# A change to a kernel

A Trainium2 kernel in raw Bass. Each change is traced through the code before it is run; then its result is given, and at the end why.

## The inputs

From the reference program:

~~~python
D_MODEL = 1024
BATCH = 1
SEQ = 512
DEPTH = 1
MIX_DIM = D_MODEL
RWKV_HEADS = 8
RWKV_HEAD_DIM = 64
RWKV_DIM = RWKV_HEADS * RWKV_HEAD_DIM
LORA_W = 64
LORA_A = 64
LORA_G = 128
DIFF_HEADS = 4
DIFF_HEAD_DIM = 64
DIFF_DIM = DIFF_HEADS * 2 * DIFF_HEAD_DIM
RWKV_COLS = 3 * RWKV_DIM + LORA_W + LORA_A + LORA_G
DIFF_COLS = 3 * DIFF_DIM
IN_COLS = RWKV_COLS + DIFF_COLS
Q_BLOCK = 128
D_FF = 2816
CONV_WIDTH = 3
DECAY_SCALE = math.exp(-0.5)
RWKV_LN_EPS = 64e-5
NORM_EPS = 1e-6
SUBLN_EPS = 1e-5
NEG_INF = -1e30
D_CONV = D_MODEL // 2
D_POOL = D_MODEL // 2
D_SC = D_MODEL // 2
CONV_A_K = 31
SC_K = 3
POOL_WINDOWS = (2, 4, 8, 16)
N_POOL_GROUPS = len(POOL_WINDOWS)
POOL_GROUP_DIM = D_POOL // N_POOL_GROUPS
POOL_OUT_DIM = D_MODEL // N_POOL_GROUPS
MAX_WINDOW = max(POOL_WINDOWS)
N_BRANCH = 3
PROJ_SPLITS = (D_CONV, 2 * D_CONV, 2 * D_CONV + D_POOL, 2 * D_CONV + D_POOL + D_SC,
               2 * D_CONV + D_POOL + 2 * D_SC, 2 * D_CONV + D_POOL + 3 * D_SC)
def setup_inputs(seed=0):
    out = dict(first_inputs(seed))
    for name, value in second_inputs(seed + 1).items():
        if name != "x":
            out[name + "_2"] = value
    return out
def setup_inputs(seed=0):
    import zlib
    import numpy as np
    out = dict(_drawn_inputs(seed))
    spreads = {}
    factors = {'k_k': 6.963,
     'ln_x_b': 4.177,
     'lambda_q1': 5.401,
     'conv_b': 2.723,
     'norm_mix_g_2': 3.634,
     'conv_a_b_2': 21.926,
     'ln_a_g_2': 34.076,
     'ln_a_b_2': 30.727,
     'pool_scale_2': 7.391,
     'norm_x_g_2': 8.0,
     'norm_mem_g_2': 8.0,
     'norm_ffn_g_2': 4.288,
     'b_rg_2': 29.867,
     'b_re_2': 49.485,
     'norm_f_g_2': 7.901}
    for name, (base, spread) in spreads.items():
        noise = np.random.default_rng([zlib.crc32(name.encode()), seed]).standard_normal(out[name].shape)
        drawn = base * np.exp(spread * noise) if base else spread * noise
        out[name] = __import__('jax').numpy.asarray(drawn.astype(out[name].dtype))
    for name, factor in factors.items():
        out[name] = (out[name] * factor).astype(out[name].dtype)
    return out
~~~

## The kernel

This version passes the check below. Parts that the changes do not touch are left out, as marked.

~~~python
import math
from contextlib import ExitStack
import concourse.bass as bass
from concourse import mybir
F32 = mybir.dt.float32
F32R = mybir.dt.float32r
ALU = mybir.AluOpType
ACT = mybir.ActivationFunctionType
AX = mybir.AxisListType
P = 128
D = 1024
S = 512
KT = D // P
TT = S // P
HD = 64
NCH = S // HD
# ... lines 17 to 19 left out
DECAY_SCALE = math.exp(-0.5)
LAM_INIT = 0.8 - 0.6 * math.exp(-0.3 * 0)
# ... lines 22 to 49 left out
PCOLS = [("ln_attn_pre", 8), ("mu", 14), ("w_decay0", 4), ("w_iclr0", 4), ("k_k", 4), ("k_a", 4), ("r_k", 4),
# ... lines 51 to 54 left out
CCOLS = [("ident", P), ("ones", P), ("blk", P), ("eps", 8), ("alibi", S), ("mask_nr", 2 * HD), ("mask_lv", LEVELS * HD),
         ("reset", S), ("spare", S), ("id64", HD), ("invcnt", 4 * POOL_PAD), ("rank", 4),
# ... lines 57 to 68 stand in the diff
        out[name] = (at, w)
        at += w
# ... lines 71 to 73 left out
def build(nc, xT, memT, wstream, params, consts, lora, poolw, normf, out):
    with ExitStack() as ctx:
# ... lines 76 to 79 left out
        def at(name, shape, offset, dt=F32):
# ... lines 81 to 98 left out
        sml = sb("sml", [64])
        rs, sd = sml[:, 0:4], sml[:, 4:8]
        lam_d, lam_e, lam_n, g08 = sml[:, 8:10], sml[:, 10:12], sml[:, 12:13], sml[:, 13:14]
        kn = sml[:, 32:40].rearrange("p (t h) -> p t h", h=2)
        vn = sml[:, 40:48].rearrange("p (t h) -> p t h", h=2)
        hn = sml[:, 48:52]
        mx = sml[:, 16:20]
        nmx = sml[:, 20:24]
        den = sml[:, 24:28]
        rden = sml[:, 28:32]
# ... lines 109 to 115 left out
        K = at("K", [4, S], ar + 8 * KB)
# ... lines 117 to 121 left out
        QT = at("QT", [4, S], ar + 40 * KB)
        KD = at("KD", [4, S], xt_off)
        DV = at("DV", [TT, S], xt_off + 8 * KB)
        SC = at("SC", [2, 2, S], ar + 48 * KB)
        SQO = sq
        ring = top_of["raw"] + 16 * KB
        AT = at("AT", [TT, S], ring + 40 * KB)
        Wt = [at("Wr", [8, S], top_of["raw"]), at("Wx", [8, S], x_off)]
        AR = at("AR", [TT, 2, P], x_off + 16 * KB)
        BT = at("BT", [S], x_off + 20 * KB)
        KH = at("KH", [S], x_off + 22 * KB)
# ... lines 133 to 145 left out
        GTt = [at(f"GT{i}", [NCH, HD], wo[i] + 10 * KB) for i in range(2)]
        STt = [at(f"ST{i}", [NCH, HD], wo[i] + 8 * KB) for i in range(2)]
        HSt = [at(f"HS{i}", [NCH, HD], wo[i] + 14 * KB) for i in range(2)]
# ... lines 149 to 216 left out
        mb = ctx.enter_context(nc.psum_tensor("mb", [P, 4, S], F32))
        def cs(name, a=0, b=None):
            o, w = CO[name]
            return cst[:, o + a:o + (w if b is None else b)]
# ... lines 221 to 223 left out
        ident, ones, blk = cs("ident"), cs("ones"), cs("blk")
# ... lines 225 to 229 left out
        acc_ready, evac, ev_used = sem("acc_ready"), sem("evac"), sem("ev_used")
# ... lines 231 to 234 left out
        names = ("lam_dot lora_act at_sc at_mx at_e at_p at_t at_te at_o at_sq at_ss at_sd at_done rk_up rk_upg "
                 "rk_sig rk_g rk_kk rk_cum rk_ksq rk_kss rk_kmx rk_ksd rk_exp rk_hat rk_bsum rk_bonus rk_tok "
# ... lines 237 to 244 left out
        def in_beats(main, side, pairs=4):
            for ct in range(pairs):
                for beat in BEATS:
                    if beat in main:
                        main[beat](ct)
                    for name in SIDE.get(beat, ()):
# ... lines 251 to 271 left out
            return (mb if hh else acc)[:, x if hh else 2 + x, :]
        def turn_bank(hh):
# ... lines 274 to 279 stand in the diff
            first = CO["alibi"][0]
            sp.dma_start(par[:, :], params).then_inc(in_par, 16)
# ... lines 282 to 362 left out
        def _(pe):
            mm = nc.tensor.matmul
            def mm3(out_, a, b, start, stop):
                mm(out_, a[0], b[0], start=start, stop=False)
                mm(out_, a[0], b[1], start=False, stop=False)
                return mm(out_, a[1], b[0], start=False, stop=stop)
# ... lines 369 to 397 left out
            def norm_sums(r, nt=TT):
                pe.wait_ge(sq_used, KT * (r + 1))
                for t in range(nt):
                    last = mm(mb[:, 0, t:t + 1], sqa[:, t * P:(t + 1) * P], ones[:, 0:1], start=True, stop=True)
                last.then_inc(st_sum, 1)
            def norm_spread(r, nt=TT):
                pe.wait_ge(rs_ready, NARROW[r])
                for t in range(nt):
                    last = mm(mb[:, 1, t * P:(t + 1) * P], rs[:, t:t + 1].to_broadcast([P, P]), ident,
# ... lines 407 to 411 left out
            def raw_blocks(name, r):
                for b in range(2):
                    n, t = B0[name] + b, T0[name] + 2 * b
                    begin_block(n, t)
                    for k in range(KT):
# ... lines 417 to 423 left out
                        if b == 0 and r in SUMMED:
                            pe.wait_ge(sq_ready, KT * r + k + 1)
                            mm(mb[:, 0, :], ones, sq[:, k % 2, :], start=(k == 0),
                               stop=(k == KT - 1)).then_inc(sq_used, 1)
                        elif b == 0 and k == KT - 1:
                            pe.wait_ge(sq_used, KT * (r + 1))
                            mm(mb[:, 0, :], ones, sqa[:, :], start=True, stop=True).then_inc(st_sum, 1)
            def pair_sums(dst, src):
                for t in range(TT):
                    last = mm(dst[:, 2 * t:2 * t + 2], src[:, t * P:(t + 1) * P],
                              blk.rearrange("p (h c) -> p h c", h=2)[:, :, 0], start=True, stop=True)
                return last
            def pair_spread(dst, src):
                for t in range(TT):
                    for hh in range(2):
                        last = mm(dst[HD * hh:HD * hh + HD, t * P:(t + 1) * P],
                                  src[:, t, hh:hh + 1].to_broadcast([P, HD]), ident, start=True, stop=True)
                return last
            def keys(ct):
                if ct < 4:
                    pe.wait_ge(s["rk_ksq"], ct + 1)
                    pair_sums(mb[:, 1, 8:16], Wt[ct % 2][:, 5, :]).then_inc(s["rk_kss"], 1)
# ... lines 446 to 457 left out
            def scores(u):
                h, i = divmod(u, TT)
# ... lines 460 to 477 stand in the diff
                for j in range(TT):
                    last = mm(mb[:, 3, j * P:S], DV[:, j, h * P:(h + 1) * P], AT[:, j, j * P:S],
                              start=(j == 0), stop=(j == TT - 1))
                last.then_inc(s["at_o"], 1)
            def head_sums(h):
                pe.wait_ge(s["at_sq"], h + 1)
                for t in range(TT):
                    last = mm(mb[:, 2, t:t + 1], SQO[:, 0, t * P:(t + 1) * P], ones[:, 0:1], start=True, stop=True)
                last.then_inc(s["at_ss"], 1)
            def head_spread(h):
                pe.wait_ge(s["at_rr"], h + 1)
                for t in range(TT):
                    last = mm(mb[:, 2, t * P:(t + 1) * P], hn[:, t:t + 1].to_broadcast([P, P]), ident,
                              start=True, stop=True)
                last.then_inc(s["at_sp"], 1)
            def up(ct):
# ... lines 494 to 503 left out
                mm(bank(0, 1), lor[0:64, 0, c], LO[0:64, :], start=True, stop=True)
                mm(bank(1, 1), lor[64:128, 0, c], LO[64:128, :], start=True, stop=True).then_inc(s["rk_up"], 1)
            def up_gate(ct):
                if ct < 4:
                    pe.wait_ge(s["rk_sig"], ct + 1)
                    mm(bank(0, 1), lor[:, 1, ct * P:(ct + 1) * P], GLO[:, :], start=True,
# ... lines 510 to 513 left out
            def turned_in(ct, i, a):
                if i:
                    pe.wait_ge(s["rk_toke"], 4 * ct + i)
                for t in range(TT):
                    last = nc.tensor.transpose(acc[:, 3, t * P:(t + 1) * P], a(t), ident)
                last.then_inc(s["rk_tok"], 1)
            def bonus(ct):
                pe.wait_ge(s["rk_toke"], 4 * ct + 4)
                mm(acc[:, 3, :], blk, Wt[ct % 2][:, 3, :], start=True, stop=True).then_inc(s["rk_bsum"], 1)
            def products(hh, x, left):
                ps = hp(hh)
                for t in range(TT):
                    for c in range(2):
                        o = t * P + HD * c
                        last = mm(bank(hh, x)[hp(c), t * P:(t + 1) * P].rearrange("p (a j) -> p a j", a=2),
# ... lines 529 to 535 stand in the diff
                    ps = hp(hh)
                    for t in range(TT):
                        for c in range(2):
                            o = t * P + HD * c
                            last = mm(turn_bank(hh)[hp(c), t * HD:(t + 1) * HD], AR[ps, t, 0, hp(c)],
# ... lines 541 to 544 left out
            def ak(ct):
                if ct:
# ... lines 547 to 552 stand in the diff
                    products(hh, 1, KH).then_inc(s["rk_ak"], 1)
            def by_halves(out_, left, right):
                for t in range(TT):
                    for c in range(2):
                        last = mm(out_[hp(c), t * HD:(t + 1) * HD], left(hp(c), t), right(hp(c), t),
                                  start=True, stop=True)
                return last
            def turn_t(hh):
                by_halves(turn_bank(hh), lambda p, t: Tm[p, hh, t, :],
                          lambda p, t: ident[p, p]).then_inc(s["rk_tt"], 1)
            def level(l):
                def run(ct):
                    for hh in range(2):
                        pe.wait_ge(s["rk_tm"], 6 * ct * 2 + 2 * (l - 1) + hh + 1)
# ... lines 567 to 572 stand in the diff
                        by_halves(bank(hh, 0), lambda p, t: TTm[p, hh, t, :],
                                  lambda p, t: Qm[p, hh, t, :]).then_inc(s["rk_t"], 1)
# ... lines 575 to 582 left out
                        turned_in(ct, 1, lambda t: V[:, ct, t * P:(t + 1) * P])
                    elif l == 3:
# ... lines 585 to 591 stand in the diff
                    else:
                        bonus(ct)
# ... lines 594 to 603 left out
            def wu(ct):
                for hh in range(2):
                    pe.wait_ge(s["rk_tte"], 12 * ct + 10 + hh + 1)
                    pe.wait_ge(s["rk_xe"], 2 * ct + hh + 1)
                    for t in range(TT):
                        for c in range(2):
                            last = mm(bank(hh, 0)[hp(c), t * P:(t + 1) * P], TTm[hp(c), hh, t, :],
                                      AXb[hp(c), t, hh].rearrange("p a b -> p (a b)"), start=True, stop=True)
                    last.then_inc(s["rk_wu"], 1)
            def gh(ct):
                for hh in range(2):
                    ps = hp(hh)
                    pe.wait_ge(s["rk_wue"], 2 * ct + hh + 1)
                    for c in range(NCH):
                        t, cp = c // 2, hp(c % 2)
                        g, h = slice(t * HD, (t + 1) * HD), slice(256 + t * HD, 256 + (t + 1) * HD)
                        mm(acc[ps, c % 2, g], WU[cp, hh, t, 0:HD], Btok[cp, t, ps], start=True, stop=True)
# ... lines 621 to 626 stand in the diff
                        for hh in range(2):
                            last = mm(bank(c, 1)[hp(hh), t * HD:(t + 1) * HD], WU[hp(c), hh, t, 0:HD],
                                      NR[hp(c), hh, t, 1, :], start=True, stop=True)
                    last.then_inc(s["rk_z"], 1)
            def y1(ct):
                for t in range(TT):
                    for c in range(2):
                        for hh in range(2):
                            o = acc[hp(hh), c, t * HD:(t + 1) * HD]
                            mm(o, WU[hp(c), hh, t, HD:P], NR[hp(c), hh, t, 1, :], start=True, stop=False)
                            last = mm(o, Vtok[hp(c), t, hp(hh)], AKRK[hp(c), hh, t, 1, :], start=False,
                                      stop=True)
                last.then_inc(s["rk_y1"], 1)
            def enter(c):
                def run(ct):
# ... lines 642 to 644 left out
                    for hh in range(2):
                        ps = slice(HD * hh, HD * hh + HD)
                        last = mm(mb[ps, 0, 0:HD], GTt[ct % 2][ps, c - 1, :], STt[ct % 2][ps, c - 1, :],
# ... lines 648 to 658 left out
            def y(ct):
# ... lines 660 to 663 left out
                for c in range(1, NCH):
                    for hh in range(2):
                        last = mm(acc[hp(hh), y_bank(ct), c * HD:(c + 1) * HD], STt[ct % 2][hp(hh), c, :],
# ... lines 667 to 671 left out
            def mu(ct):
                pe.wait_ge(s["rk_ys"], ct + 1)
                mm(mean_bank(ct), blk, Wt[ct % 2][:, 0, :], start=True, stop=True).then_inc(s["rk_mu"], 1)
                if ct == 3:
                    out_first((1,))
            def var(ct):
                pe.wait_ge(s["rk_dsq"], ct + 1)
                pair_sums(var_bank(ct), Wt[ct % 2][:, 2, :]).then_inc(s["rk_var"], 1)
                if ct == 3:
                    out_first((2,))
            up(0)
            up_gate(0)
            def last_mu(ct):
                if ct == 3:
                    mu(ct)
# ... lines 687 to 690 left out
            main = {"nr": nr, "ak": ak, "wu": wu, "gh": gh, "y1": y1, "y": y, "mu": last_mu, "var": last_var}
            main |= {f"l{l}": level(l) for l in range(1, LEVELS)} | {f"s{c}": enter(c) for c in range(2, NCH)}
            in_beats(main, {"scores": scores, "turn": turn, "head_out": head_out, "head_sums": head_sums,
                            "up": up, "up_gate": up_gate})
# ... lines 695 to 728 left out
            def pooled(m):
# ... lines 730 to 733 left out
                mm(mb[:, 2 + m % 2, :], pw[:, m // 2, (m % 2) * P:(m % 2 + 1) * P], PL[:, m // 2, :],
# ... lines 735 to 751 left out
            for b in range(4):
                n, t = B0["gate"] + 10 + b, T0["gate"] + 24 + 2 * b
                block_tiles(n, t, n % RING, t % 4)
                if b == 0:
                    pe.wait_ge(s["la_in"], 1)
                    mm(mb[:, 0, :], ones, sqa[:, :], start=True, stop=True).then_inc(s["la_mu"], 1)
                elif b == 1:
                    pe.wait_ge(s["la_sum"], 4)
                    for x in range(TT):
                        last = mm(mb[:, 1, x:x + 1], sqa[:, x * P:(x + 1) * P], ones[:, 0:1], start=True,
                                  stop=True)
                    last.then_inc(s["la_var"], 1)
                elif b == 2:
                    pe.wait_ge(s["la_rr"], 1)
                    for y in range(TT):
                        last = mm(mb[:, 1, y * P:(y + 1) * P], hn[:, y:y + 1].to_broadcast([P, P]), ident,
# ... lines 768 to 784 left out
            def x_scores(u):
# ... lines 786 to 789 left out
                for k in range(2):
                    last = mm(x_bank(u), QX[:, 2 * h + k, i * P:(i + 1) * P], KX[:, 2 * h + k, :],
                              start=(k == 0), stop=(k == 1))
                last.then_inc(s["xs_sc"], 1)
            def x_turn(u):
# ... lines 795 to 797 left out
                for j in range(2):
                    last = nc.tensor.transpose(mb[:, 2 + u % 2, j * P:(j + 1) * P], PX[:, u % 2, j * P:(j + 1) * P],
                                               ident)
                last.then_inc(s["xs_t"], 1)
            def x_out(h):
# ... lines 803 to 805 left out
                for v in range(2):
                    for j in range(2):
                        last = mm(acc[:, v, :], VX[:, j, h * 256 + v * P:h * 256 + (v + 1) * P], PTx[:, j, :],
# ... lines 809 to 831 left out
            for t in range(TT):
                last = nc.tensor.transpose(acc[:, t, 0:P], LGT[:, t * P:(t + 1) * P], ident)
            last.then_inc(s["rt_lg"], 1)
            def spread_gate(i, e):
# ... lines 836 to 839 left out
                for t in range(TT):
                    last = mm(mb[:, 2 + e % 2, t * P:(t + 1) * P], gcur[:, t, e:e + 1].to_broadcast([P, P]), ident,
# ... lines 842 to 865 left out
            def turn_rows(q):
                t, half = q // 2, q % 2
                for k in range(4):
                    last = nc.tensor.transpose(acc[:, 2 + q % 2, k * P:(k + 1) * P],
                                               XT[:, 4 * half + k, t * P:(t + 1) * P], ident)
                last.then_inc(s["f_tok"], 1)
            def gathered(i, first=False, last_group=False):
# ... lines 873 to 875 left out
                def turn_hidden(b):
# ... lines 877 to 881 left out
                    nc.tensor.transpose(mb[:, 2 + b % 2, 0:P], tmp[:, b % 2, P:2 * P], ident).then_inc(s["f_ht"], 1)
# ... lines 883 to 928 left out
            for q in range(8):
# ... lines 930 to 933 left out
                for k in range(4):
                    last = nc.tensor.transpose(mb[:, 2 + q % 2, k * P:(k + 1) * P],
                                               XTG[:, 4 * half + k, t * P:(t + 1) * P], ident)
                last.then_inc(s["f_tok"], 1)
            pe.wait_ge(s["f_mask"], 1)
            for t in range(TT + 1):
                for j in range(min(t + 1, TT)):
                    last = mm(mb[:, 0, t * 16:(t + 1) * 16], (uptor if j == t else onesr)[:, :],
# ... lines 942 to 966 left out
        def _(act):
            actv = nc.scalar.activation
            chain_n = [0]
            def link(ins):
                chain_n[0] += 1
                ins.then_inc(achain, 1)
                act.wait_ge(achain, chain_n[0])
# ... lines 974 to 1016 left out
            def norm_root(r, nt=TT, preload=True):
                if preload:
                    actv(sml[:, 60:61], cs("eps", 0, 1), ACT.Sqrt)
                if r in WIDE:
# ... lines 1021 to 1024 left out
                    actv(sqa[:, :], mb[:, 0, :], ACT.Sqrt, bias=cs("eps", 0, 1), scale=1.0 / D).then_inc(sd_ready, 1)
                    return
                else:
                    act.wait_ge(st_sum, OTHERS[r])
                    sums = mb[:, 0, 0:nt]
                actv(sd[:, 0:nt], sums, ACT.Sqrt, bias=cs("eps", 0, 1), scale=1.0 / D).then_inc(sd_ready, 1)
# ... lines 1031 to 1050 left out
            for b in range(13):
                if 0 < b < 10:
                    ahead(B0["in"] + b)
                if b == 10:
# ... lines 1055 to 1058 left out
                    actv(lam_e, lam_d, ACT.Exp).then_inc(s["lora_act"], 1)
                    act.wait_ge(s["rk_kk"], 1)
                    actv(Wt[0][:, 5, :], Wt[0][:, 4, :], ACT.Square).then_inc(s["rk_ksq"], 1)
                elif b == 11:
                    act.wait_ge(s["rk_kss"], 1)
                    actv(kn, mb[:, 1, 8:16].rearrange("p (t h) -> p t h", h=2), ACT.Sqrt).then_inc(s["rk_ksd"], 1)
                    actv(sml[:, 60:61], cs("eps", 0, 1), ACT.Exp)
                for t in (2 * b, 2 * b + 1):
# ... lines 1067 to 1069 left out
                    elif t < 18:
                        direct(t, QT[:, t - 14, :], acc[:, t % 4, :], 0.125)
# ... lines 1072 to 1077 left out
            def exp(u):
                w = (u % TT + 1) * P
                act.wait_ge(s["at_mx"], u + 1)
                for c in range(2):
                    x = 2 * (u % 2) + c
                    last = actv(SC[:, u % 2, c, 0:w], SC[:, u % 2, c, 0:w], ACT.Exp, bias=nmx[:, x:x + 1],
                                accum_out=den[:, x:x + 1])
# ... lines 1085 to 1094 stand in the diff
                actv(SQO[:, 0, :], mb[:, 3, :], ACT.Square).then_inc(s["at_sq"], 1)
            def head_root(h):
                act.wait_ge(s["at_ss"], h + 1)
                actv(hn, mb[:, 2, 0:TT], ACT.Sqrt, bias=cs("eps", 1, 2), scale=1.0 / P).then_inc(s["at_sd"], 1)
            def gbuf(ct):
                return ev[:, ct % 2, 2:S + 2]
            def up(ct):
                if ct < 4:
                    W = Wt[ct % 2]
# ... lines 1104 to 1106 left out
            def up_gate(ct):
                if ct < 4:
                    W = Wt[ct % 2]
                    act.wait_ge(s["rk_upg"], ct + 1)
                    actv(gbuf(ct), bank(0, 1), ACT.Copy).then_inc(s["rk_g"], 1)
            def key_square(ct):
                if ct < 4:
                    W = Wt[ct % 2]
                    act.wait_ge(s["rk_kk"], ct + 1)
                    actv(W[:, 5, :], W[:, 4, :], ACT.Square).then_inc(s["rk_ksq"], 1)
            def exps(ct):
                if ct < 4:
                    W = Wt[ct % 2]
                    act.wait_ge(s["rk_cum"], ct + 1)
                    actv(W[:, 6, :], W[:, 2, :], ACT.Exp)
                    actv(W[:, 7, :], W[:, 2, :], ACT.Exp, scale=-1.0)
                    actv(W[:, 3, :], W[:, 3, :], ACT.Exp).then_inc(s["rk_exp"], 1)
                    actv(sml[:, 60:61], cs("eps", 0, 1), ACT.Sqrt)
# ... lines 1125 to 1140 left out
            def turned_t(l):
                def run(ct):
# ... lines 1143 to 1145 left out
                    if l == 1:
                        if ct < 3:
                            act.wait_ge(s["rk_kss"], ct + 2)
# ... lines 1149 to 1165 stand in the diff
                    act.wait_ge(s["rk_wu"], 2 * ct + hh + 1)
                    actv(flat(WU[:, hh]), bank(hh, 0), ACT.Copy).then_inc(s["rk_wue"], 1)
            def gh(ct):
# ... lines 1169 to 1171 left out
            def mu(ct):
                W = Wt[ct % 2]
                act.wait_ge(s["rk_d"], ct + 1)
                actv(W[:, 2, :], W[:, 1, :], ACT.Square).then_inc(s["rk_dsq"], 1)
            def var(ct):
                act.wait_ge(s["rk_var"], ct + 1)
                actv(vn, var_bank(ct)[:, 0:2 * TT].rearrange("p (t h) -> p t h", h=2), ACT.Sqrt, bias=cs("eps", 2, 3),
                     scale=1.0 / HD).then_inc(s["rk_sd"], 1)
            def affine(ct):
                W = Wt[ct % 2]
                act.wait_ge(s["rk_vs"], 2 * ct + 2)
                actv(W[:, 1, :], W[:, 1, :], ACT.Identity, bias=pr("ln_x_b", ct),
                     scale=pr("ln_x_w", ct)).then_inc(s["rk_sd"], 1)
            def before_mu(ct):
                key_square(ct + 1)
                if ct:
                    mu(ct - 1)
            def last_mu(ct):
                if ct == 3:
                    mu(ct)
# ... lines 1192 to 1194 left out
            up(0)
            up_gate(0)
            exps(0)
            main = {"ak": before_mu, "wu": wu, "gh": gh, "mu": last_mu, "var": last_var}
            main |= {f"l{l}": turned_t(l) for l in range(1, LEVELS)}
            in_beats(main, {"exp": exp, "turned": turned, "head_square": head_square, "head_root": head_root,
                            "up": up, "up_gate": up_gate, "exps": exps})
# ... lines 1202 to 1282 left out
            for b in range(4):
# ... lines 1284 to 1294 left out
                elif b == 1:
                    actv(sml[:, 60:61], cs("eps", 0, 1), ACT.Sqrt)
                    act.wait_ge(s["la_var"], 1)
                    actv(hn, mb[:, 1, 0:TT], ACT.Sqrt, bias=cs("eps", 0, 1),
# ... lines 1299 to 1339 left out
            def x_exp(u):
                act.wait_ge(s["xs_mx"], u + 1)
                actv(EXx[:, u % 2, :], x_bank(u), ACT.Exp, bias=nmx[:, u % 4:u % 4 + 1],
# ... lines 1343 to 1375 left out
            actv(sml[:, 60:61], cs("eps", 0, 1), ACT.Sqrt)
# ... lines 1377 to 1386 left out
            def gathered(i, first=False, last=False):
# ... lines 1388 to 1415 left out
                if last:
                    actv(sml[:, 63:64], cs("eps", 0, 1), ACT.Sqrt)
# ... lines 1418 to 1435 left out
            for x in range(2):
                a, e = ((1, 2), (11, 12))[x]
                act.wait_ge(s["rt_sub"], 1 + x)
                actv(rt[:, e, :], rt[:, a, :], ACT.Exp).then_inc(s["rt_exp"], 1)
# ... lines 1440 to 1450 left out
            def row_sums(first, per):
                for t in range(TT):
# ... lines 1453 to 1455 left out
                    link(actv(fsd[:, t:t + 1], fss[:, t:t + 1], ACT.Sqrt, bias=cs("eps", 0, 1), scale=1.0 / D))
                    act.nop().then_inc(s["fs_ready"], 1)
            chained = chain_n[0]
            with act.If(crowded > 0):
# ... lines 1460 to 1464 left out
                actv(sml[:, 63:64], cs("eps", 0, 1), ACT.Sqrt)
# ... lines 1466 to 1472 left out
            with act.Else():
                act.nop().then_inc(s["f_ye"], 1)
                actv(sml[:, 62:63], cs("eps", 0, 1), ACT.Silu)
# ... lines 1476 to 1481 left out
        def _(dve):
            v = nc.vector
            state = {"sem": dchain, "base": 0, "n": 0}
            def link(ins):
                state["n"] += 1
                ins.then_inc(state["sem"], 1)
                dve.wait_ge(state["sem"], state["base"] + state["n"])
# ... lines 1489 to 1584 left out
            dsts = [LO[:, :], GLO[:, :]] + [K[:, c, :] for c in range(4)] + [R[:, c, :] for c in range(4)] \
                + [V[:, c, :] for c in range(4)]
            for t, dst in enumerate(dsts):
# ... lines 1588 to 1592 left out
                v.scalar_tensor_tensor(out=dst, in0=tmp[:, t % 2, :], scalar=pr("mu", t), in1=e[:, 2:S + 2],
# ... lines 1594 to 1607 left out
            link(v.tensor_scalar(g08, pr("subln", 0), 1.0 - LAM_INIT, None, ALU.mult))
            link(v.tensor_scalar(pr("k_a", 0, 4), pr("k_a", 0, 4), 0.5, None, ALU.mult))
# ... lines 1610 to 1616 stand in the diff
                dve.wait_ge(s["at_sc"], u + 1)
                if u >= 2:
# ... lines 1619 to 1628 stand in the diff
                dve.wait_ge(s["at_e"], u + 1)
                link(v.reciprocal(rden[:, x:x + 2], den[:, x:x + 2]))
                link(v.tensor_scalar(rden[:, x + 1:x + 2], rden[:, x + 1:x + 2], lam_n, None, ALU.mult))
                link(v.tensor_scalar(a, a, rden[:, x:x + 1], None, ALU.mult))
                v.scalar_tensor_tensor(out=a, in0=b, scalar=rden[:, x + 1:x + 2], in1=a, op0=ALU.mult,
                                       op1=ALU.add).then_inc(s["at_p"], 1)
            def head_norm(h):
                dve.wait_ge(s["at_sp"], h + 1)
                link(v.tensor_scalar(tmp[:, 0, :], mb[:, 2, :], g08, None, ALU.mult))
                v.tensor_tensor(OO[:, h, :], mb[:, 3, :], tmp[:, 0, :], ALU.mult).then_inc(s["at_done"], 1)
# ... lines 1639 to 1641 left out
            def decay(ct):
                if ct < 4:
                    W = Wt[ct % 2]
                    dve.wait_ge(s["rk_sig"], ct + 1)
                    link(v.tensor_scalar(W[:, 0, :], W[:, 0, :], -0.5 * DECAY_SCALE, -0.5 * DECAY_SCALE, ALU.mult, ALU.add))
                    link(v.tensor_tensor_scan(W[:, 2, :], cs("reset"), W[:, 0, :], 0.0, ALU.mult, ALU.add))
                    v.tensor_tensor(W[:, 3, :], W[:, 2, :], W[:, 0, :], ALU.subtract).then_inc(s["rk_cum"], 1)
            def keys(ct):
                if ct < 4:
                    v.tensor_scalar(Wt[ct % 2][:, 4, :], K[:, ct, :], pr("k_k", ct), None,
                                    ALU.mult).then_inc(s["rk_kk"], 1)
            def keys_by_norm(ct):
                if ct < 4:
                    W = Wt[ct % 2]
                    dve.wait_ge(s["rk_ks"], ct + 1)
                    v.tensor_tensor(W[:, 4, :], W[:, 4, :], mb[:, 1, :], ALU.mult).then_inc(s["rk_kmx"], 1)
            def pc_of(ct):
                a = Wt[ct % 2][:, 6, :].rearrange("p (c j) -> p c j", c=NCH)
                return a[:, :, HD - 1:HD].to_broadcast([P, NCH, HD])
            def mix_in(ks):
                for k in ks:
                    split(R[:, k, :] if k < 4 else OO[:, k - 4, :], MX[k][0][:, :], MX[k][1][:, :], s["mixed"])
            def scaled(ct):
                if ct == 4:
                    low(B0["out"])
                else:
                    W = Wt[ct % 2]
                    Kc = K[:, ct, :]
# ... lines 1670 to 1678 left out
            def hats(ct):
                if ct < 4:
                    W = Wt[ct % 2]
# ... lines 1682 to 1684 left out
            def by_chunk(a):
                return a.rearrange("p (c j) -> p c j", c=NCH)
            def hat_r(ct):
                if ct == 4:
                    mix_in((0, 1))
                else:
# ... lines 1691 to 1702 stand in the diff
                    mix_in((2, 4))
                else:
                    W = Wt[ct % 2]
                    v.scalar_tensor_tensor(out=AR[:, :, 0, :], in0=by_tok(W[:, 4, :]), scalar=-1.0,
# ... lines 1707 to 1725 stand in the diff
                                ALU.mult)
            def by_tok(a):
                return a.rearrange("p (t c) -> p t c", t=TT)
# ... lines 1729 to 1734 stand in the diff
                    masked(NR, hh, 0)
                    dve.wait_ge(s["rk_q"], 12 * ct + hh + 1)
                    link(v.tensor_tensor(Qm[:, hh], by_tok(turn_bank(hh)), lv(0), ALU.mult))
                    v.tensor_tensor(Tm[:, hh], Qm[:, hh], cs("id64").unsqueeze(1).to_broadcast([P, TT, HD]),
                                    ALU.add).then_inc(s["rk_tm"], 1)
            def ak(ct):
                if ct:
                    mu(ct - 1)
# ... lines 1743 to 1750 stand in the diff
                        dve.wait_ge(s["rk_q"], 12 * ct + 2 * l + hh + 1)
                        v.tensor_tensor(Qm[:, hh], by_tok(bank(hh, 0)[:, 0:TT * HD]), lv(l),
                                        ALU.mult).then_inc(s["rk_qm"], 1)
                    if ct and l == 2:
# ... lines 1755 to 1762 stand in the diff
                        normed(ct - 1, 1)
                    for hh in range(2):
                        dve.wait_ge(s["rk_t"], 10 * ct + 2 * (l - 1) + hh + 1)
# ... lines 1766 to 1777 stand in the diff
                                ALU.add).then_inc(s["rk_gs"], 1)
                v.tensor_copy(ST[:, 1, :], HS[:, 0, :]).then_inc(s["rk_st"], 1)
# ... lines 1780 to 1783 left out
            def y1(ct):
# ... lines 1785 to 1789 left out
                v.tensor_copy(Wt[ct % 2][:, 0, 0:HD], BON[:, 0:HD])
# ... lines 1791 to 1796 left out
            def y(ct):
                dve.wait_ge(s["rk_y"], ct + 1)
                v.tensor_tensor(Wt[ct % 2][:, 0, HD:], acc[:, y_bank(ct), HD:], BON[:, HD:], ALU.add).then_inc(s["rk_ys"], 1)
            def mu(ct):
                W = Wt[ct % 2]
# ... lines 1802 to 1807 left out
            def normed(ct, step):
                W = Wt[ct % 2]
                if step == 0:
                    dve.wait_ge(s["rk_vs"], 2 * ct + 1)
                    v.tensor_tensor(W[:, 1, :], W[:, 1, :], mb[:, 1, :], ALU.mult).then_inc(s["rk_vs"], 1)
                else:
                    dve.wait_ge(s["rk_sd"], 2 * ct + 2)
                    v.tensor_tensor(R[:, ct, :], W[:, 1, :], ev[:, ct % 2, 2:S + 2], ALU.mult).then_inc(s["rk_done"], 1)
            def last_mu(ct):
                if ct == 3:
                    mu(ct)
                    head_norm(ct)
# ... lines 1820 to 1826 left out
            decay(0)
            scaled(0)
# ... lines 1829 to 1839 stand in the diff
            v.tensor_tensor(R[:, 3, :], Wt[1][:, 1, :], ev[:, 1, 2:S + 2], ALU.mult).then_inc(s["rk_done"], 1)
            dve.wait_ge(s["rk_done"], 4)
            mix_in((3,))
# ... lines 1843 to 1989 left out
            for g in range(4):
# ... lines 1991 to 2002 left out
                link(v.tensor_tensor(tmp[:, 0, 0:POOL_PAD], cur[:, POOL_PAD:2 * POOL_PAD],
                                     cs("invcnt", g * POOL_PAD, (g + 1) * POOL_PAD), ALU.mult))
# ... lines 2005 to 2329 left out
def pack(inputs):
    import numpy as np
    g = {n: np.asarray(a) for n, a in inputs.items()}
    W = {n: g[n][0] for n in ("w_in", "w_out", "w_up", "w_down", "w_in_2", "w_a_out_2", "w_c_out_2", "w_o_2",
                              "w_xq_2", "w_xkv_2", "w_xo_2", "w_e_gate_2", "w_e_up_2", "w_e_down_2")}
# ... lines 2335 to 2339 left out
    tiles = []
# ... lines 2341 to 2378 left out
    mu = cols(g["mu_shift"][0])
# ... lines 2380 to 2410 left out
def constants():
# ... lines 2412 to 2414 left out
    same = i // HD == j // HD
# ... lines 2416 to 2418 left out
    eps = np.broadcast_to(np.array([[1e-6, 1e-5, 64e-5] + [0.0] * 5]), (P, 8))
# ... lines 2420 to 2441 left out
~~~

## The check

Each version is built for the chip and then run in the instruction-level simulator with its race detector on. The run must end, and the outputs must be finite and agree with the reference within bounds. A version can fail by a data race, a semaphore race, a deadlock, NaN or inf, wrong values, a read of memory that it has not written, or a refusal by the build. The simulator fills memory that was never written with NaN and refuses most reads of bytes that still belong to an earlier tile. The race detector takes semaphore waits and drains, with what follows from them, as order. Queue order serves between TensorE's matmuls and transposes, except in the row-tile case below; on another engine it does not order a compute instruction's write after an earlier compute instruction's read, whatever the distance. It also counts as data races, when nothing orders them, two engines on one PSUM bank and 32-partition quadrant, reads included; two matmuls from different row tiles of one tiling mode into one bank and quadrant; and two Pool instructions in which different Q7 cores both read or both write the same 16 partitions, the cores being counted from each operand's start partition. A wait on an engine's compute instruction covers its earlier compute instructions. Most reads of SBUF or PSUM bytes last written under another tensor's name are refused, padding included.

## Change 1, to the kernel above

~~~diff
--- before.py
+++ after.py
@@ -57,12 +57,10 @@
          ("upto", P), ("count", P), ("token", 2 * TT), ("base", 16)]
 BEATS = ["nr", "ak", "l1", "l2", "l3", "l4", "l5", "x", "wu", "gh", "s2", "s3", "y1", "s4", "s5", "s6", "s7",
          "y", "mu", "var"]
-SIDE = {"l1": ["scores0", "max0"], "l2": ["exp0", "weights0"],
-        "l3": ["turn0", "turned0", "scores1", "max1"], "l4": ["exp1", "weights1"],
-        "l5": ["turn1", "turned1", "scores2"], "x": ["max2"], "wu": ["exp2", "weights2"],
-        "gh": ["turn2", "turned2"], "s2": ["up", "scores3", "max3"], "s3": ["decay", "up_gate", "exp3", "exps"],
+SIDE = {"l1": ["scores0", "scores1"], "l2": ["max1"], "l3": ["weights1"], "l4": ["scores2"], "x": ["weights2"],
+        "wu": ["turn2", "turned2"], "s2": ["up", "max3"], "s3": ["decay", "up_gate", "exp3", "exps"],
         "s4": ["weights3", "scaled"], "s5": ["turn3", "turned3", "hats", "hat_r"], "s6": ["out", "square", "hat"],
-        "s7": ["sums", "ends_r"], "y": ["root"], "mu": ["ends"]}
+        "s7": ["sums", "more"], "y": ["root"], "mu": ["ends"]}
 def offsets(cols):
     at, out = 0, {}
     for name, w in cols:
@@ -274,6 +272,13 @@
             return acc[:, 1 - hh, 0:TT * HD]
         def hp(c):
             return slice(HD * c, HD * c + HD)
+        def score_of(u, c):
+            i = u % TT
+            w = (i + 1) * P
+            return mb[:, 2 + i, c * w:(c + 1) * w] if i < 2 else mb[:, 2 + c, 0:w]
+        def turned_of(u):
+            i = u % TT
+            return mb[:, 2, P * (i == 1):P * (i == 1) + (i + 1) * P]
         block = ctx.enter_context(nc.Block())
         @block.sync
         def _(sp):
@@ -460,18 +465,18 @@
                 if u == 0:
                     pe.wait_ge(evac, 26)
                 else:
-                    pe.wait_ge(s["at_te"], u)
+                    pe.wait_ge(s["at_te"], u - (i == 1))
                     if i == 0:
                         pe.wait_ge(s["at_done"], h)
                 w = (i + 1) * P
                 for c in range(2):
-                    last = mm(mb[:, 2 + c, 0:w], QT[64 * c:64 * c + 64, h, i * P:(i + 1) * P],
+                    last = mm(score_of(u, c), QT[64 * c:64 * c + 64, h, i * P:(i + 1) * P],
                               KD[64 * c:64 * c + 64, h, 0:w], start=True, stop=True)
                 last.then_inc(s["at_sc"], 1)
             def turn(u):
                 pe.wait_ge(s["at_p"], u + 1)
                 for j in range(u % TT + 1):
-                    last = nc.tensor.transpose(mb[:, 2, j * P:(j + 1) * P], SC[:, u % 2, 0, j * P:(j + 1) * P], ident)
+                    last = nc.tensor.transpose(turned_of(u)[:, j * P:(j + 1) * P], SC[:, u % 2, 0, j * P:(j + 1) * P], ident)
                 last.then_inc(s["at_t"], 1)
             def head_out(h):
                 pe.wait_ge(s["at_te"], TT * (h + 1))
@@ -529,7 +534,7 @@
                                   left[ps, o:o + HD], AR[ps, t, :, hp(c)], start=True, stop=True)
                 return last
             def nr(ct):
-                pe.wait_ge(s["rk_hat"], 2 * ct + 1)
+                pe.wait_ge(s["rk_hat"], 3 * ct + 1)
                 for hh in range(2):
                     products(hh, 0, BT).then_inc(s["rk_nr"], 1)
                 for hh in range(2):
@@ -547,6 +552,7 @@
                     mu(ct - 1)
                 else:
                     pe.wait_ge(s["rk_g"], 1)
+                pe.wait_ge(s["rk_hat"], 3 * ct + 2)
                 for hh in range(2):
                     if hh and ct:
                         pe.wait_ge(s["rk_d"], ct)
@@ -567,6 +573,9 @@
                         by_halves(bank(hh, 0), lambda p, t: NR[p, hh, t, 0, :],
                                   lambda p, t: Tm[p, hh, t, :]).then_inc(s["rk_q"], 1)
                         turn_t(hh)
+                    if l == 4:
+                        turn(TT * ct)
+                        turn(TT * ct + 1)
                     for hh in range(2):
                         pe.wait_ge(s["rk_qm"], 10 * ct + 2 * (l - 1) + hh + 1)
                         pe.wait_ge(s["rk_tte"], 12 * ct + 2 * (l - 1) + hh + 1)
@@ -585,7 +594,7 @@
                         if ct:
                             pe.wait_ge(s["rk_vs"], 2 * ct)
                         key_spread(ct + 1)
-                        pe.wait_ge(s["rk_hat"], 2 * ct + 2)
+                        pe.wait_ge(s["rk_hat"], 3 * ct + 3)
                         turned_in(ct, 2, lambda t: Wt[ct % 2][:, 0, t * P:(t + 1) * P])
                     elif l == 4:
                         turned_in(ct, 3, lambda t: Wt[ct % 2][:, 2, t * P:(t + 1) * P])
@@ -621,6 +630,7 @@
                         mm(acc[ps, c % 2, h], Btok[cp, t, ps], WU[cp, hh, t, HD:P], start=True, stop=False)
                         last = mm(acc[ps, c % 2, h], Ktok[cp, t, ps], Vtok[cp, t, ps], start=False, stop=True)
                     last.then_inc(s["rk_gh"], 1)
+                scores(TT * ct + 3)
                 pe.wait_ge(s["rk_bonus"], ct + 1)
                 for c in range(2):
                     for t in range(TT):
@@ -1085,10 +1095,10 @@
                 last.then_inc(s["at_e"], 1)
             def turned(u):
                 h, i = divmod(u, TT)
-                act.wait_ge(s["at_t"], u + 1)
+                act.wait_ge(s["at_t"], u + 1 + (i == 0))
                 if i == 0 and h:
                     act.wait_ge(s["at_o"], h)
-                actv(AT[:, 0:i + 1, i * P:(i + 1) * P], mb[:, 2, 0:(i + 1) * P].rearrange("p (a b) -> p a b", b=P),
+                actv(AT[:, 0:i + 1, i * P:(i + 1) * P], turned_of(u).rearrange("p (a b) -> p a b", b=P),
                      ACT.Copy).then_inc(s["at_te"], 1)
             def head_square(h):
                 act.wait_ge(s["at_o"], h + 1)
@@ -1149,17 +1159,24 @@
                         if ct:
                             var(ct - 1)
                         roots(ct + 1)
-                        actv(sml[:, 60:61], cs("eps", 0, 1), ACT.Exp)
                         act.wait_ge(s["rk_tok"], 4 * ct + 1)
                         actv(AXb[:, :, :, 0, :], acc[:, 3, :].rearrange("p (t h c) -> p t h c", t=TT, h=2),
                              ACT.Copy).then_inc(s["rk_toke"], 1)
                     elif l < LEVELS - 1:
+                        if l == 2:
+                            actv(sml[:, 60:61], cs("eps", 0, 1), ACT.Exp)
+                        if l < 4:
+                            exp(TT * ct + l - 2)
+                        else:
+                            turned(TT * ct)
+                            turned(TT * ct + 1)
+                            if ct:
+                                affine(ct - 1)
                         copied(ct, l - 1, flat((Vtok, Btok, Ktok)[l - 2][:, :, :]))
-                        if ct and l == 3:
-                            affine(ct - 1)
                     elif l == LEVELS - 1:
                         ax(ct)
                         turned_t(LEVELS)(ct)
+                        exp(TT * ct + 2)
                 return run
             def wu(ct):
                 for hh in range(2):
@@ -1610,7 +1627,7 @@
             v.tensor_scalar(pr("w_decay0", 0, 8), pr("w_decay0", 0, 8), 0.5, None, ALU.mult).then_inc(s["lora_act"], 1)
             v.tensor_scalar(GLO[:, :], GLO[:, :], 0.5, 0.5, ALU.mult, ALU.add).then_inc(s["lora_act"], 1)
             lowered[0] = B0["out"] + 3
-            def att_max(u):
+            def att_scaled(u):
                 h, i = divmod(u, TT)
                 w = (i + 1) * P
                 slope = 2.0 ** (-8.0 * (h + 1) / 4)
@@ -1619,10 +1636,15 @@
                     dve.wait_ge(s["at_t"], u - 1)
                 for c in range(2):
                     link(v.scalar_tensor_tensor(out=SC[:, u % 2, c, 0:w], in0=cs("alibi", S - w, S), scalar=slope,
-                                                in1=mb[:, 2 + c, 0:w], op0=ALU.mult, op1=ALU.add))
+                                                in1=score_of(u, c), op0=ALU.mult, op1=ALU.add))
+            def att_top(u):
+                w = (u % TT + 1) * P
                 x = slice(2 * (u % 2), 2 * (u % 2) + 2)
                 link(v.tensor_reduce(mx[:, x], SC[:, u % 2, :, 0:w], AX.X, ALU.max))
                 v.tensor_scalar(nmx[:, x], mx[:, x], -1.0, None, ALU.mult).then_inc(s["at_mx"], 1)
+            def att_max(u):
+                att_scaled(u)
+                att_top(u)
             def att_weights(u):
                 w, x = (u % TT + 1) * P, 2 * (u % 2)
                 a, b = SC[:, u % 2, 0, 0:w], SC[:, u % 2, 1, 0:w]
@@ -1691,12 +1713,6 @@
                     W = Wt[ct % 2]
                     dve.wait_ge(s["rk_exp"], ct + 1)
                     v.tensor_tensor(AR[:, :, 1, :], by_tok(R[:, ct, :]), by_tok(W[:, 6, :]), ALU.mult)
-                    link(v.tensor_tensor(KH[:, :], K[:, ct, :], W[:, 7, :], ALU.mult))
-            def ends_r(ct):
-                if ct == 4:
-                    mix_in((5, 6))
-                else:
-                    v.tensor_tensor(by_chunk(Wt[ct % 2][:, 2, :]), by_chunk(KH[:, :]), pc_of(ct), ALU.mult)
             def hat(ct):
                 if ct == 4:
                     dve.wait_ge(s["at_t"], 16)
@@ -1707,19 +1723,27 @@
                                            in1=by_tok(W[:, 3, :]), op0=ALU.mult, op1=ALU.mult)
                     v.scalar_tensor_tensor(out=BT[:, :], in0=W[:, 1, :], scalar=0.5, in1=W[:, 7, :], op0=ALU.mult,
                                            op1=ALU.mult).then_inc(s["rk_hat"], 1)
+            def more_in(ct):
+                if ct == 4:
+                    mix_in((5, 6))
+            def key_hat(ct):
+                v.tensor_tensor(KH[:, :], K[:, ct, :], Wt[ct % 2][:, 7, :], ALU.mult).then_inc(s["rk_hat"], 1)
             def last_in(ct):
                 if ct == 4:
                     dve.wait_ge(s["at_done"], 4)
                     mix_in((7,))
             def ends(ct):
                 W = Wt[ct % 2]
-                dve.wait_ge(s["rk_hat"], 2 * ct + 1)
+                dve.wait_ge(s["rk_hat"], 3 * ct + 2)
+                v.tensor_tensor(by_chunk(W[:, 2, :]), by_chunk(KH[:, :]), pc_of(ct), ALU.mult)
                 v.tensor_tensor(by_chunk(W[:, 0, :]), by_chunk(BT[:, :]), pc_of(ct), ALU.mult)
                 v.scalar_tensor_tensor(out=W[:, 3, :], in0=R[:, ct, :], scalar=pr("r_k", ct), in1=K[:, ct, :],
                                        op0=ALU.mult, op1=ALU.mult).then_inc(s["rk_hat"], 1)
             def bonus(ct):
                 dve.wait_ge(s["rk_bsum"], ct + 1)
                 v.tensor_tensor(BON[:, :], acc[:, 3, :], V[:, ct, :], ALU.mult).then_inc(s["rk_bonus"], 1)
+                link(v.tensor_tensor(GTt[ct % 2][:, :, :], cs("id64").unsqueeze(1).to_broadcast([P, NCH, HD]), pc_of(ct),
+                                     ALU.mult))
             def masked(dst, hh, x):
                 mask = cs("mask_nr").unsqueeze(1).to_broadcast([P, TT, P])
                 v.tensor_tensor(dst[:, hh].rearrange("p t a b -> p t (a b)"), by_tok(bank(hh, x)), mask,
@@ -1729,6 +1753,7 @@
             def lv(l):
                 return cs("mask_lv", l * HD, (l + 1) * HD).unsqueeze(1).to_broadcast([P, TT, HD])
             def nr(ct):
+                key_hat(ct)
                 keys(ct + 1)
                 for hh in range(2):
                     dve.wait_ge(s["rk_nr"], 2 * ct + hh + 1)
@@ -1743,8 +1768,6 @@
                 for hh in range(2):
                     dve.wait_ge(s["rk_ak"], 2 * ct + hh + 1)
                     masked(AKRK, hh, 1)
-                if ct:
-                    head_norm(ct - 1)
             def level(l):
                 def run(ct):
                     for hh in range(2):
@@ -1755,8 +1778,13 @@
                         var(ct - 1)
                     if l == 2:
                         key_root(ct + 1)
-                    if ct and l == 3:
-                        normed(ct - 1, 0)
+                        att_max(TT * ct)
+                    if l == 5:
+                        att_scaled(TT * ct + 2)
+                    if l == 3:
+                        if ct:
+                            normed(ct - 1, 0)
+                        att_weights(TT * ct)
                     if l == 4:
                         keys_by_norm(ct + 1)
                     if ct and l == 4:
@@ -1766,12 +1794,14 @@
                         v.tensor_tensor(Tm[:, hh], Tm[:, hh], by_tok(bank(hh, 0)[:, 0:TT * HD]),
                                         ALU.add).then_inc(s["rk_tm"], 1)
                     if l == 1:
+                        if ct:
+                            head_norm(ct - 1)
                         ends(ct)
+                    if l == 5:
+                        att_top(TT * ct + 2)
                 return run
             def gh(ct):
                 GT, ST, HS = GTt[ct % 2], STt[ct % 2], HSt[ct % 2]
-                link(v.tensor_tensor(GT[:, :, :], cs("id64").unsqueeze(1).to_broadcast([P, NCH, HD]), pc_of(ct),
-                                     ALU.mult))
                 dve.wait_ge(s["rk_hs"], ct + 1)
                 g2 = GT[:, :, :].rearrange("p (t a) j -> p a t j", a=2)
                 v.tensor_tensor(g2, g2, acc[:, 0:2, 0:256].rearrange("p a (t j) -> p a t j", t=TT),
@@ -1829,11 +1859,10 @@
             hats(0)
             hat_r(0)
             hat(0)
-            ends_r(0)
             main = {"nr": nr, "ak": ak, "x": bonus, "gh": gh, "y1": y1, "y": y, "mu": last_mu, "var": last_var}
             main |= {f"l{l}": level(l) for l in range(1, LEVELS)} | {f"s{c}": enter(c) for c in range(2, NCH)}
             in_beats(main, {"max": att_max, "weights": att_weights, "head_root": head_root,
-                            "decay": decay, "hat_r": hat_r, "scaled": scaled, "hats": hats, "hat": hat, "ends": last_in, "ends_r": ends_r})
+                            "decay": decay, "hat_r": hat_r, "scaled": scaled, "hats": hats, "hat": hat, "ends": last_in, "more": more_in})
             dve.wait_ge(s["rk_vs"], 7)
             link(v.tensor_tensor(Wt[1][:, 1, :], Wt[1][:, 1, :], mb[:, 1, :], ALU.mult))
             link(v.tensor_scalar(Wt[1][:, 1, :], Wt[1][:, 1, :], pr("ln_x_w", 3), pr("ln_x_b", 3), ALU.mult, ALU.add))
~~~

### Trace

1. The hunks in order.
   - SIDE: units 0 and 1 are scored at l1; max1 at l2, weights1 at l3, scores2 at l4, weights2 at x, turn2/turned2 at wu. scores3, exp0 to exp2, turn0/1 and max0/2 move into code.
   - `score_of`, `turned_of`: new PSUM layout in mb banks 2 and 3.
   - `scores`: wait `at_te >= u - (i == 1)`. `turn`: output `turned_of(u)`.
   - PE `nr`, `ak`, l3: `rk_hat` counts go from 2 to 3 per ct.
   - PE `level(4)`: turn(4ct), turn(4ct+1) before the T products. PE `gh` or what follows it: scores(4ct+3).
   - ACT `turned`: wait `at_t >= u+1+(i==0)`. `turned_t`: exp0, exp1, turned0/1, affine, exp2 placed by level.
   - DVE: att_max split; KH and the W[2] ends moved; GT's first product moved to `bonus`; head_norm moved from ak to l1; att_scaled/att_top inside the levels.

2. PSUM layout. Unit 0 has w=128: mb bank 2, columns 0:128 and 128:256. Unit 1 has w=256: bank 3, columns 0:256 and 256:512. Unit 2 has w=384: banks 2 and 3, columns 0:384. Unit 3 has w=512: both banks whole. turned_of: unit 0 bank 2, 0:128; unit 1 bank 2, 128:384; unit 2 bank 2, 0:384; unit 3, 0:512. Every matmul stays inside one bank. c selects rows 64c of QT, so the two matmuls of a score pair come from different row tiles (K=64, tile rows 0 and 64).

3. Is that pair a collision? Before, c=0 wrote bank 2 and c=1 wrote bank 3. Now unit 0 puts both into `mb[:, 2, ...]`: QT[0:64] as row tile 0 into bank 2 columns 0:128, then QT[64:128] as row tile 64 into bank 2 columns 128:256. Output partitions are 0:128 for both, so all four quadrants are shared. Both belong to the same tiling mode, 64 rows by 128 columns. Unit 1 does the same in bank 3. The Trainium skill (PSUM, bank collisions) says different row tiles may not access the same bank at once, that software must order them, and that two such TensorE writes raise the error even at disjoint columns.

4. Does any line order the two? `for c in range(2): last = mm(score_of(u, c), ...)` has no wait between trips, and only `last.then_inc(s["at_sc"], 1)` follows. In unit 0 the second matmul follows the first directly. Queue order serves TensorE except across row tiles of one tiling mode in one bank and quadrant, so nothing closes this.

5. Does the passing code keep this rule elsewhere? `bank(hh, x)` returns `(mb if hh else acc)`: hh=0 (left[0:64]) goes to acc and hh=1 (left[64:128]) goes to mb, different banks per row half. `turn_bank(hh)` returns acc[:, 1-hh], again separate. `up` uses bank(0,1) and bank(1,1) for lor[0:64] and lor[64:128]. `z` writes `bank(c, 1)[hp(hh)]` with rows hp(c), so the row tile c selects the bank. `y1` writes `acc[hp(hh), c]` with rows hp(c), again one bank per row tile.

6. Test against by_halves, `out_[hp(c), ...]` from `left(hp(c), t)`: row tile c writes partitions 64c, so one bank but different quadrants. `products` uses left[ps] for one hh and outputs hp(c): one row tile per bank. `wu` writes hp(c) from hp(c). `pair_spread` contracts 128 rows. So each printed use avoids two row tiles in one bank and quadrant, and the new score placement is the exception.

7. Wait counts of scores. Unit 1 waits `at_te >= 0`, unit 0 of head h waits at_te >= 4h and at_done >= h. Unit 1 writes bank 3, which head_norm(h-1) reads; at_done >= h from unit 0 covers it. head_norm runs at DVE l1 for ct=h. PE's l1 order has scores as a side after the level, and head_norm comes at the end of DVE l1, which needs rk_t from PE l1 already issued. No cycle there.

8. turned(0) waits at_t >= 2, meaning both turns are done, so ACT reads bank 2 only after PE's unit 1 transpose. turned(4h) waits at_t >= 4h+2, which turn(4h+1) gives. Turn(0) writes bank 2 over unit 0's scores: at_p(1) follows the DVE read. Turn 1 needs at_p >= 2, from weights1 at the DVE l3 side. PE l4 runs turn(0), turn(1) before the T matmuls; DVE l3 does not need anything of PE l4, so this closes. scores(2) waits at_te >= 2, from ACT l4. ACT l4's turned precedes `copied`, and PE scores2 is a side after l4, which closes.

9. DVE max0 in l2: att_scaled(0) needs at_sc >= 1, while PE may still write unit 1 in bank 3 as DVE reads bank 2: different banks. DVE reads unit 1 in bank 3 after at_sc 2. ACT exp0 at l2 waits at_mx 1 and exp1 at l3 waits at_mx 2, from the DVE l2 side. att_weights(0) at DVE l3 waits at_e >= 1. In order.

10. rk_hat: hat gives 1, key_hat gives 2, ends gives 3 per ct. PE nr waits 3ct+1, ak 3ct+2, l3 3ct+3: consistent. DVE `ends` waits 3ct+2 for BT and KH. KH is overwritten by key_hat(ct+1) after ends(ct) read it on the same engine, with many waits between. W[2] is now written at l1, read by PE turned_in at l4 after the rk_hat wait in l3; closed.

11. GT's first product in `bonus` reads pc_of(ct), W[6], with a `link`. The gh update waits rk_hs. GTt alternates by ct, and GT(ct-2) was read by PE enter long before. Closed.

12. att_top(2) in DVE l5 and exp2 in ACT l5 precede these. No cycle shows in the printed lines.

13. Weighing: semaphore totals and the deadlock candidates close. The first score unit of head 0 writes bank 2, all quadrants, from row tiles 0 and 64 back to back with no wait; it recurs for unit 1 and every head. This is met at beat l1 of ct=0 on every schedule, before any value could differ. The forecast is a PSUM bank conflict reported as a data race.

Verdict before the run: it fails with a data race (chance of passing: 4 in 100).

### Result

The version failed with a data race.

~~~text
PsumBankConflict: PSUM bank conflict (core 0): PE WRITE(mb) and the earlier PE WRITE(mb) both use PSUM bank 6, partitions 0-31, and nothing orders them: the earlier instruction is PE instruction #841 and engine PE is only synchronized with PE instructions through #816. PSUM collision: two Tensor Engine matmuls from different row tiles (stationary operands at SBUF partitions 0 and 64, tiling mode 64x128) write the same PSUM bank quadrant (partitions 0-127 and 0-127) without ordering. The PE array runs different row tiles of one tiling mode concurrently; on trn2 this is NRT error 1004 (PSUM_COLLISION) at 4 or more fp32 columns per matmul and silently wrong sums at 1-2 columns.
Prior Instruction I-1644 :  PE Matmult wait:S[evac]>=26 out=[dt.float32@mb_set+1024:[[2048, 128], [1, 128]]] in=[dt.float32@KD_71_set:[[2048, 64], [1, 128]], dt.float32@QT_70_set:[[2048, 64], [1, 128]]] start_tensor_calc=True stop_tensor_calc=True tile_size=(64, 128) tile_position=(0, 0) 
Current Instruction I-1645 :  PE Matmult out=[dt.float32@mb_set+1152:[[2048, 128], [1, 128]]] in=[dt.float32@KD_71_set+131072:[[2048, 64], [1, 128]], dt.float32@QT_70_set+131072:[[2048, 64], [1, 128]]] start_tensor_calc=True stop_tensor_calc=True tile_size=(64, 128) tile_position=(64, 0)  update:S[at_sc]++1
~~~

## Trying a fix

Step 3 found it: instructions I-1644 and I-1645 are unit 0's pair, KD partitions 0 and 64, both in bank 6 (`mb` bank 2). A repair gives each `c` its bank; units 0 and 1 then share banks, so `att_scaled(0)` must await both.

~~~diff
--- before.py
+++ after.py
@@ -276,5 +276,5 @@
             i = u % TT
             w = (i + 1) * P
-            return mb[:, 2 + i, c * w:(c + 1) * w] if i < 2 else mb[:, 2 + c, 0:w]
+            return mb[:, 2 + c, P * (i == 1):P * (i == 1) + w]
         def turned_of(u):
             i = u % TT
@@ -1632,5 +1632,5 @@
                 w = (i + 1) * P
                 slope = 2.0 ** (-8.0 * (h + 1) / 4)
-                dve.wait_ge(s["at_sc"], u + 1)
+                dve.wait_ge(s["at_sc"], u + 1 + (i == 0))
                 if u >= 2:
                     dve.wait_ge(s["at_t"], u - 1)
~~~

Row tile 0 now writes only bank 2 and row tile 64 only bank 3, with units 0 and 1 in columns 0:128 and 128:384. The longer `at_sc` wait is fed by `scores1` on the l1 side, which needs nothing from `max0`. `turn(0)` awaits `at_p`, which follows `max1`, so unit 1 is already read. The remaining risk is a second fault in the moved beats that touches left-out lines. Chance of passing: 77 in 100.

The patched version passed the check.

The patch cures the fault: the run confirms that a bank per row tile, with the longer `at_sc` wait, passes the check; the patched version was not run on a chip. Neither edit was tested alone. It gives up one overlap, the Vector read of unit 0 while the Tensor engine scores unit 1; the beats that the change moved stay. The feared second fault did not show.

## Why change 1 failed

The rule comes from the Trainium skill's PSUM page: two matmuls from different row tiles of one tiling mode may not write one bank and quadrant unordered. The original `scores` loop had the same unordered pair, protected by `mb[:, 2 + c, 0:w]`, a bank for each row tile.

A chip would be harmed: the skill gives error 1004 for such writes at 4 or more columns, and these have 128.

The trace in hindsight. Step 3 found the pair and step 4 decided it, since no wait stands between the trips. Step 13 named the first place, unit 0 of head 0, as the message does. Step 3's words "even at disjoint columns" rest on a measurement of two different engines; for row tiles the rule goes by bank and quadrant, and the message reports it here for columns 0:128 and 128:256.

The pass shows that the waits of the patched version hold in the simulator. It does not test step 9 on the failing layout, where units 0 and 1 had a bank each; in the patched version they share banks 2 and 3 of `mb`, and the longer `at_sc` wait takes the place of that separation. Unit 1's pair in bank 3 of `mb` is the same fault, not reached by the failing run, and the edit of `score_of` removes it too.

Step 12 limits itself to printed lines. Step 11's early reads of GTt and step 7's freedom from a cycle rest partly on left-out lines.

To carry over. When a change packs the results of matmuls into fewer PSUM banks, check that different row tiles of one tiling mode do not write one bank and quadrant with nothing but queue order between them. If the banks are then kept apart by row tile but shared between units, recheck every reader and later writer of those banks.
